# A change to a kernel

A Trainium2 kernel in raw Bass. Each change is traced through the code before it is run; then its result is given, and at the end why.

## The inputs

From the reference program:

~~~python
D_MODEL = 1024
BATCH = 1
SEQ = 512
DEPTH = 1
SSM_CH = 16
D_SSM = 512
SSM_GROUPS = D_SSM // SSM_CH
SSM_STATE = 64
N_HEADS = 8
HEAD_DIM = 64
D_ATTN = N_HEADS * HEAD_DIM
D_MIX = D_SSM + D_ATTN
IDX_HEADS = 8
IDX_DIM = 64
TOPK_MAX = 256
Q_BLOCK = 128
D_FF = 2816
CONV_W = 3
ROPE_THETA = 10000.0
EPS = 1e-6
D_IN_PROJ = D_SSM + 3 * D_ATTN + IDX_HEADS * IDX_DIM + IDX_DIM + IDX_HEADS
kernel_name = "hymba_s5_dsa_convffn_adaln"
~~~

The reference program's inputs, by name, type and shape:

~~~text
x: float32 [1, 512, 1024]
c: float32 [1, 1024]
positions: int32 [1, 512]
w_ada: float32 [1, 1024, 6144]
b_ada: float32 [1, 6144]
norm_mix: float32 [1, 1024]
w_in: float32 [1, 1024, 2632]
ssm_log_dt: float32 [1, 32]
ssm_a_re: float32 [1, 32, 64]
ssm_a_im: float32 [1, 32, 64]
ssm_b_re: float32 [1, 32, 64, 16]
ssm_b_im: float32 [1, 32, 64, 16]
ssm_c_re: float32 [1, 32, 16, 64]
ssm_c_im: float32 [1, 32, 16, 64]
ssm_d: float32 [1, 512]
ssm_w_glu: float32 [1, 512, 512]
ssm_b_glu: float32 [1, 512]
q_norm: float32 [1, 64]
k_norm: float32 [1, 64]
out_norm_ssm: float32 [1, 512]
out_norm_attn: float32 [1, 512]
w_out: float32 [1, 1024, 1024]
norm_ffn: float32 [1, 1024]
w_up: float32 [1, 1024, 5632]
conv_w: float32 [1, 3, 5632]
conv_b: float32 [1, 5632]
w_down: float32 [1, 2816, 1024]
~~~

## The kernel

This version passes the check below. Parts that the changes do not touch are left out, as marked.

~~~python
import math
from contextlib import ExitStack
import numpy as np
import concourse.bass as bass
from concourse import mybir
F32 = mybir.dt.float32
F32R = mybir.dt.float32r
I32 = mybir.dt.int32
ALU = mybir.AluOpType
ACT = mybir.ActivationFunctionType
AX = mybir.AxisListType.X
P = 128
SEQ, D_MODEL = 512, 1024
TT, KD = SEQ // P, D_MODEL // P
HEADS, HD = 8, 64
HALF = HD // 2
CH, GROUPS, STATE = 16, 32, 64
GP = GROUPS // 2
GH = GP // 2
NG = 2 * GH
CHUNK = 8
NCH = SEQ // CHUNK
# ... lines 23 to 50 left out
ADA_DVE = (8, 6)
X_BANKS = (6, 7, 4)
# ... lines 53 to 59 stand in the diff
S5_LAST_G = 21
GELU_AT = {17: 0, 20: 1}
ADA_STEPS = {21: 1, 22: 1, 23: 1, 24: 3, 25: 2, 26: 2, 27: 2}
# ... lines 63 to 72 stand in the diff
LO_DVE = U_GLU
def layer(nc, x, c, positions, w_ada, b_ada, norm_mix, w_in, ssm_log_dt, ssm_a_re, ssm_a_im, ssm_b_re,
          ssm_b_im, ssm_c_re, ssm_c_im, ssm_d, ssm_w_glu, ssm_b_glu, q_norm, k_norm, out_norm_ssm,
# ... lines 76 to 82 stand in the diff
        def sem(name):
            return ctx.enter_context(nc.semaphore(name))
        bank = [ctx.enter_context(nc.psum_tensor(f"bank{i}", [P, 512], F32)) for i in range(8)]
# ... lines 86 to 89 left out
        ident = sb("ident", [P, P])
# ... lines 91 to 97 left out
        wi = sb("wi", [P, TT, HEADS])
        stat = sb("stat", [P, 640])
        up32 = sb("up32", [P, 2, 512])
# ... lines 101 to 104 left out
        s5_mem = sb("s5_mem", [P, 8192])
        mixer = ExitStack()
        arena = sb("arena", [P, ARENA], stack=mixer)
        def cut(a, *shape):
            n = math.prod(shape)
            assert a + n <= ARENA
            v = arena[:, a:a + n]
            names = "abcd"[:len(shape)]
            if len(shape) == 1:
                return v
            return v.rearrange(f"p ({' '.join(names)}) -> p {' '.join(names)}",
                               **{k: s for k, s in zip(names, shape)})
# ... lines 117 to 125 left out
        bias = [cut(21160, P)] + score[1:]
        rope = cut(22440, 6, TT, HD)
# ... lines 128 to 134 stand in the diff
        ada_first_acc = cut(16384, 2, 2, 512)
        halves = [[cut(a, 2, D_MODEL) for a in (26024, 28072)],
                  [s5_mem[:, a:a + 2048].rearrange("p (k n) -> p k n", k=2) for a in (2048, 6144)],
                  [cut(a, 2, D_MODEL) for a in (0, 2048)], [cut(a, 2, D_MODEL) for a in (4096, 14336)]]
        ada_late = [halves[i] for i in (0, 1, 0, 0, 2, 3)]
        gate2_w = [cut(3072, 4, D_MODEL), cut(7168, 4, D_MODEL)]
        gate1_row, gate2_row = cut(13056, D_MODEL), cut(26024, D_MODEL)
# ... lines 142 to 155 stand in the diff
        turn_part = [cut(17408, 512), cut(17920, 512)]
        s5_p = cut(18688, 24, GP)
# ... lines 158 to 171 stand in the diff
        chunk_rows = xh[0:NCH, :, :].rearrange("c a n -> c (a n)")
        chunk_in = chunk_rows.rearrange("c (i n) -> c i n", i=CHUNK)
        group_in = xh[NCH:2 * NCH, :, :].rearrange("c a n -> c (a n)").rearrange("c (g m) -> c g m", g=GROUPS)
# ... lines 175 to 213 left out
        S = {n: sem(n) for n in (
# ... lines 215 to 222 left out
            "logit_ready", "prob_ready", "prob_turned", "prob_t_ready", "pv_done", "y_attn_ready", "u_loaded",
# ... lines 224 to 238 stand in the diff
        def unit_view(buf, n, *shape):
            k, m = shape
            return buf[:, slot(n), 0:k * m].rearrange("p (k m) -> p k m", k=k)
        def turned_state(E, link, half, part, spare):
            by_group = lambda v: v.rearrange("p (g c) -> p g c", g=GH)[:, :, 0:NCH - 1]
            gs = slice(GH * half, GH * (half + 1))
            a, b = (by_group(s5_t[half][:, r, :]) for r in range(2))
            e1, e2 = turn[:, 0, gs, 0:NCH - 1], turn[:, 1, gs, 0:NCH - 1]
            x, z = s5_x[half][:, part, :, 1:NCH], by_group(spare)
# ... lines 248 to 251 left out
        def source_of_v(E, link, half, part):
            gs = slice(GH * half, GH * (half + 1))
            vt, t1 = s5_vt[half], vt_part.rearrange("p (g j h) -> p g j h", g=GH, j=CHUNK)
# ... lines 255 to 263 left out
            else:
                link(E.tensor_tensor(t1, bi, pr, ALU.mult))
                E.tensor_tensor(vt[:, 1], vt[:, 1], t1, ALU.add).then_inc(S["vt_ready"], 1)
        block = ctx.enter_context(nc.Block())
        @block.sync
        def _(sp):
            def load(dst, src, s):
                sp.dma_start(dst, src).then_inc(S[s], 16)
            def unit(n, dst, src):
                if n >= 2:
                    sp.wait_ge(S["lo_ready"], n - 1)
                sp.dma_start(dst, src).then_inc(S[f"raw_loaded{slot(n)}"], 16)
# ... lines 276 to 290 left out
            for n0 in (U_QI, U_K, U_Q, U_U, U_V):
# ... lines 292 to 296 left out
                if n0 == U_QI:
                    sp.wait_ge(S["ada_acc_ready"], 1)
                    load(tail_raw, w_in_k[:, :, 2560:2560 + TAIL], "tail_raw")
                    for i, bsrc in enumerate((ssm_b_re, ssm_b_im)):
                        load(s5_b[:, i], bsrc[0].rearrange("(g q) p h -> (q p) g h", q=2), "s5_loaded")
                if n0 == U_K:
                    sp.wait_ge(S["x_t_ready"], KD)
                    for i, csrc in enumerate((ssm_c_re, ssm_c_im)):
                        for q in range(2):
                            load(c_rows[:, i, :, q, :], csrc[0].rearrange("(a g) h p -> (g h) a p", a=4), "c_rows_loaded")
                if n0 == U_V:
                    for t in range(TT):
                        sp.wait_ge(S["proj_read"], 12 + t + 1)
                        sp.dma_start(u_dram[t * P:(t + 1) * P, :], v_tok[:, t, :]).then_inc(S["u_stored"], 16)
            sp.wait_ge(S["c_t"], 1)
            sp.wait_ge(S["u_stored"], 16 * TT)
            load(chunk_rows, u_dram.rearrange("(c i) n -> c (i n)", i=CHUNK), "u_loaded")
            unit(U_GLU, unit_view(w_raw, U_GLU, 4, 512), ssm_w_glu[0].rearrange("(k p) n -> p k n", p=P))
            w_out_k = w_out[0].rearrange("(k p) n -> p k n", p=P)
            def out_unit(n):
# ... lines 317 to 333 stand in the diff
                load(y_ssm[:, :, ns], y_dram.rearrange("(a p) n -> p a n", p=P)[:, :, ns], f"y_loaded{half}")
            for half in range(2):
                for part in range(2):
                    sp.wait_ge(S[f"s5_state{half}{part}"], 1)
            sp.wait_ge(S["y_mm"], 2)
            later_ada(0, (0,))
            y_load(0)
            sp.wait_ge(S["y_mm"], 4)
# ... lines 342 to 344 left out
            load(gate1_row, b_ada[0, 2048:3072].partition_broadcast(P), "gate1_row")
            out_unit(1)
            sp.wait_ge(S["ada_used"], 1)
# ... lines 348 to 350 left out
            sp.wait_ge(S["ada_used"], 3)
            later_ada(3)
            out_unit(2)
            sp.wait_ge(S["y_attn_ready"], TT)
            later_ada(4)
            out_unit(3)
            sp.wait_ge(S["ada_used"], 4)
            later_ada(5)
            w_up_k = w_up[0].rearrange("(k p) (s n) -> p k s n", p=P, s=2)
            def up_units(j):
                for kh in range(2):
                    sp.wait_ge(S["lo_ready"], j * 2 + (U_UP + kh - 1))
# ... lines 363 to 367 left out
            sp.wait_ge(S["ada_used"], 6)
# ... lines 369 to 373 left out
            with sp.Fori(0, FT // 2 - 1, 2) as j:
                for i in range(2):
                    sp.wait_ge(S["lo_ready"], j + (U_DOWN + i - 1))
# ... lines 377 to 380 left out
            sp.wait_ge(S["lo_ready"], UNITS - 2)
# ... lines 382 to 386 left out
            for t in range(TT):
                for nb in range(2):
                    sp.wait_ge(S["sum_ready"], 2 * t + nb + 1)
                    sp.dma_start(out_rows[:, t, 512 * nb:512 * nb + 512], xh[:, t, 512 * nb:512 * nb + 512]
                                 ).then_inc(S["stored"], 16)
            sp.wait_ge(S["stored"], 16 * 2 * TT)
# ... lines 393 to 398 left out
        def _(pool):
            G = nc.gpsimd
            chain = [0]
            def link(ins):
                chain[0] += 1
                ins.then_inc(S["pool_chain"], 1)
                pool.wait_ge(S["pool_chain"], chain[0])
# ... lines 406 to 417 stand in the diff
            def future(t):
                pool.wait_ge(S["relu_used"], HEADS * t)
# ... lines 420 to 422 left out
            def weigh_lags(half):
                gs = slice(GH * half, GH * (half + 1))
                w = lag_w[half]
                t1 = up32[:].rearrange("p a n -> p (a n)").rearrange("p (g l h) -> p g l h", g=GH, l=CHUNK)
# ... lines 427 to 435 stand in the diff
                G.tensor_tensor(o_i, cr, ni, ALU.mult)
                link(G.tensor_tensor(t1, ci, pr, ALU.mult))
                G.tensor_tensor(o_i, o_i, t1, ALU.add).then_inc(S["lag_w_ready"], 1)
                pool.wait_ge(S["lag_w_ready"], half + 1)
            def turn_step(n):
                w1, w2, w3, w4, q1, q2 = (s5_p[:, i] for i in (20, 21, 22, 23, 4, 5))
                if n == 1:
                    pool.wait_ge(S["s5_params"], 1)
# ... lines 444 to 446 left out
                    G.tensor_copy(w3, s5_p[:, 17])
                    link(G.tensor_copy(w4, s5_p[:, 18]))
                t1, t2 = (v[:, 0:GP * n].rearrange("p (g c) -> p g c", g=GP) for v in turn_part)
                a_r, a_i = turn[:, 0, :, 0:n], turn[:, 1, :, 0:n]
                o_r, o_i = turn[:, 0, :, n:2 * n], turn[:, 1, :, n:2 * n]
                f_r, f_i = (v.unsqueeze(2).broadcast_to([P, GP, n]) for v in (w3, w4))
                G.tensor_tensor(o_r, a_r, f_r, ALU.mult)
                G.tensor_tensor(t1, a_i, f_i, ALU.mult)
                G.tensor_tensor(o_i, a_r, f_i, ALU.mult)
# ... lines 456 to 459 left out
                G.tensor_tensor(o_r, o_r, t1, ALU.subtract)
                ins = G.tensor_tensor(o_i, o_i, t2, ALU.add)
                if 2 * n == NCH:
                    ins.then_inc(S["turn_ready"], 1)
                    return
                G.tensor_tensor(w3, w1, w2, ALU.subtract)
# ... lines 466 to 472 stand in the diff
                    link(G.tensor_tensor(o_i, a_r, a_i, ALU.mult))
                    G.tensor_tensor(o_r, w1, w2, ALU.subtract)
                    link(G.tensor_tensor(o_i, o_i, o_i, ALU.add))
                lr, li = (vec_cols[:, a:a + GP] for a in (C_ARE, C_AIM))
                lb_r, lb_i, den, n1 = (s5_p[:, i] for i in (10, 11, 14, 15))
                pool.wait_ge(S["s5_sin"], 1)
                G.tensor_tensor(lb_r, mag, cos_t, ALU.mult)
                link(G.tensor_tensor(lb_i, mag, sin_t, ALU.mult))
# ... lines 481 to 484 left out
                link(G.tensor_tensor(n1, lb_r, ones[:, 0:GP], ALU.subtract))
# ... lines 486 to 493 left out
                for n in (1, 2, 4):
                    a_r, a_i = power[:, 0, 1:n + 1, :], power[:, 1, 1:n + 1, :]
                    b_r, b_i = (power[:, i, n, :].unsqueeze(1).broadcast_to([P, n, GP]) for i in range(2))
                    o_r, o_i = (power[:, i, n + 1:2 * n + 1, :] for i in range(2))
# ... lines 498 to 505 left out
                for j in range(CHUNK):
                    G.tensor_copy(power_back[:, :, j, :], power[:, :, CHUNK - 1 - j, :])
                pool.wait_ge(S["s5_loaded"], 32)
                pool.wait_ge(S["rot_ready"], 5)
                by_channel = lambda v: v.unsqueeze(2).broadcast_to([P, GP, CH])
                G.tensor_tensor(s5_bb[:, 0], s5_b[:, 0], by_channel(cf_r), ALU.mult)
                G.tensor_tensor(bb_part[0], s5_b[:, 1], by_channel(cf_i), ALU.mult)
                G.tensor_tensor(s5_bb[:, 1], s5_b[:, 0], by_channel(cf_i), ALU.mult)
                link(G.tensor_tensor(bb_part[1], s5_b[:, 1], by_channel(cf_r), ALU.mult))
                G.tensor_tensor(s5_bb[:, 0], s5_bb[:, 0], bb_part[0], ALU.subtract)
                G.tensor_tensor(s5_bb[:, 1], s5_bb[:, 1], bb_part[1], ALU.add).then_inc(S["s5_bb_ready"], 1)
                square(ur, ui, cos_t, sin_t)
                square(w3, w4, ur, ui)
                square(ur, ui, w3, w4)
                link(G.tensor_tensor(r8, mag, mag, ALU.mult))
                link(G.tensor_tensor(r8, r8, r8, ALU.mult))
# ... lines 522 to 542 stand in the diff
            turn_step(32)
            future(3)
            pool.wait_ge(S["turn_ready"], 1)
            pool.wait_ge(S["vt_ready"], 1)
            for part in range(3):
                source_of_v(G, link, 1, part)
            pool.wait_ge(S["rot_ready"], 9)
# ... lines 550 to 555 stand in the diff
            pool.wait_ge(S["s5_state10"], 1)
            pool.wait_ge(S["s5_state11"], 1)
# ... lines 558 to 571 left out
        def _(act):
            chain = [0]
            def link(ins):
                chain[0] += 1
                ins.then_inc(S["act_chain"], 1)
                act.wait_ge(S["act_chain"], chain[0])
# ... lines 578 to 583 left out
            def load(dst, src, s):
                act.dma_start(dst, src).then_inc(S[s], 16)
            rows = lambda v, n: v.rearrange("(a p) -> a p", a=n)
# ... lines 587 to 592 left out
            load(vec_rows[64:68, 0, :], rows(out_norm_ssm[0], 4), "rows_loaded")
            load(vec_rows[68:72, 0, :], rows(out_norm_attn[0], 4), "rows_loaded")
            load(vec_rows[0:88, 1, :], conv_w[0, 0:2, :].rearrange("j (a p) -> (j a) p", p=P), "rows_loaded")
            load(vec_rows[0:44, 2, :], rows(conv_w[0, 2, :], 44), "rows_loaded")
            load(vec_rows[44:88, 2, :], rows(conv_b[0], 44), "rows_loaded")
# ... lines 598 to 606 left out
            nc.scalar.activation(vec_cols[:], bank[4][:, 0:296], ACT.Copy).then_inc(S["vec_cols_ready"], 1)
            act.wait_ge(S["rstd_x_ready"], 1)
# ... lines 609 to 621 stand in the diff
                    act.dma_start(pos_i, positions[0].rearrange("(a p) -> p a", p=P), allow_slow_non_contiguous=True
                                  ).then_inc(S["pos_loaded"], 16)
                    load(inv_bc, inv_freq[0].partition_broadcast(P), "bc_loaded")
# ... lines 625 to 633 stand in the diff
                if k >= 2:
                    act.wait_ge(S["act_in_ready"], k - 1)
                nc.scalar.activation(up32[:, k % 2, :], bank[X_BANKS[k % 3]][:], ACT.Identity, scale=scale1[:, k:k + 1],
# ... lines 637 to 667 left out
            nc.scalar.activation(s5_p[:, 8:10], s5_p[:, 6:8], ACT.Sin).then_inc(S["s5_sin"], 1)
# ... lines 669 to 674 left out
            for r in range(2):
                for q in range(2):
                    hp = slice(64 * q, 64 * q + 64)
# ... lines 678 to 736 left out
            for t in range(2):
                act.wait_ge(S["v_mm"], t + 1)
# ... lines 739 to 742 left out
            for i in range(2):
                gs = slice(NG * i, NG * (i + 1))
                nc.scalar.activation(
                    group_in[:, gs, :].rearrange("c g (i h) -> c g i h", i=CHUNK),
                    chunk_in.rearrange("c i (g h) -> c g i h", g=GROUPS)[:, gs], ACT.Copy).then_inc(S["u_grouped"], 1)
            def s5(stage, half, part):
# ... lines 749 to 753 left out
                if stage == "glu":
# ... lines 755 to 758 left out
                    nc.scalar.activation(up32[:, t % 2, :], bank[6 + t % 2][:], ACT.Tanh, scale=0.5).then_inc(S["tanh_z"], 1)
                    return
                if stage == "values":
                    t = half
                    act.wait_ge(*((S["v_mm"], 3) if t == 2 else (S["weights_used"], U_V + 2)))
                    nc.scalar.activation(v_tok[:, t, :], bank[4 + t][:], ACT.Copy).then_inc(S["proj_read"], 1)
                    return
                for b in range(2):
                    i = 2 * part + b
                    src = bank[6 + b]
                    if stage == "V":
                        act.wait_ge(S["v_t"], 4 * half + i + 1)
                        nc.scalar.activation(s5_v[half][:, 2 * i:2 * i + 2],
                                             src[:].rearrange("p (g r n) -> p g r n", g=2, r=2), ACT.Copy
# ... lines 773 to 786 stand in the diff
                        g = GH * half + 4 * i
                        for q in range(2):
                            ins = nc.scalar.activation(
                                chunk_in.rearrange("c i (g q h) -> c q g i h", q=2, h=CH)[:, q, g:g + 4],
                                src[NCH * q:NCH * (q + 1), :].rearrange("c (g i h) -> c g i h", g=4, i=CHUNK), ACT.Copy)
                        ins.then_inc(S["y_read"], 1)
                if stage == "y":
                    ns = slice(256 * half, 256 * half + 256)
                    act.wait_ge(S["y_read"], 2 * half + 2)
                    act.dma_start(y_dram.rearrange("(c i) n -> c i n", i=CHUNK)[:, :, ns], chunk_in[:, :, ns]
                                  ).then_inc(S[f"y_stored{half}"], 16)
            def turned_probs(i):
                t = i // HEADS
# ... lines 800 to 826 left out
            for i in range(ATT_UNITS):
# ... lines 828 to 833 left out
                if i in GELU_AT:
                    half = GELU_AT[i]
                    ns = slice(256 * half, 256 * half + 256)
                    act.wait_ge(S[f"y_loaded{half}"], 16)
# ... lines 838 to 846 stand in the diff
            turned_probs(ATT_UNITS - 1)
# ... lines 848 to 897 left out
            def up_out(j):
# ... lines 899 to 914 left out
                for q in range(2):
                    act.wait_ge(S["ff32_ready"], j * 2 + (q + 1))
                    nc.scalar.activation(ff_hi[:, bass.ds(j * 2 + q, 1), :].rearrange("p a t -> p (a t)"),
                                         up32[:, q, :], ACT.Copy).then_inc(S["ff_hi_ready"], 1)
# ... lines 919 to 924 left out
        def _(dve):
            V = nc.vector
            count = {}
            def link(ins, s="dve_chain"):
                count[s] = count.get(s, 0) + 1
                ins.then_inc(S[s], 1)
                dve.wait_ge(S[s], count[s])
# ... lines 932 to 934 left out
            def signal(ins, s):
                count[s] = count.get(s, 0) + 1
                ins.then_inc(S[s], 1)
# ... lines 938 to 973 left out
            V.tensor_copy(vec_rows[32:32 + GP, 3, :].rearrange("g (q p) -> g q p", q=2),
                          dt_rows[32:32 + GP, :].unsqueeze(2).broadcast_to([GP, 2, 64])).then_inc(S["dt_spread"], 1)
            def ada(half, ks):
                for k in ks:
                    if k % 4 == 0:
                        dve.wait_ge(S[f"ada_first_loaded{2 * half + k // 4}"], 32)
                    dst, src = ada_first_acc[:, half], ada_first[:, half, k]
# ... lines 981 to 993 left out
            def late_ada(n, steps=range(4)):
                acc = ada_late_acc[n // 2]
                for k in steps:
                    src = ada_late[n][k // 2][:, k % 2, :] if n < 6 else gate2_w[n - 6][:, k, :]
# ... lines 998 to 1021 left out
            def split(k, s, ready):
                n = k
# ... lines 1024 to 1030 stand in the diff
            sin_t, cos_t = s5_p[:, 8], s5_p[:, 9]
            lb_r, lb_i, cf_r, cf_i, den, n1, n2, ur, ui, r8, w1, w2, w3, w4 = (s5_p[:, i] for i in range(10, 24))
            for k in range(KD):
# ... lines 1034 to 1036 left out
                elif k == 3:
# ... lines 1038 to 1042 left out
                    for i in range(2):
                        link(V.tensor_tensor(ang[:, :, HALF * i:HALF * (i + 1)], pos_f.unsqueeze(2).broadcast_to([P, TT, HALF]),
                                             inv_bc.unsqueeze(1).broadcast_to([P, TT, HALF]), ALU.mult))
# ... lines 1046 to 1115 left out
            def top_k(rounds, ending):
                for tiles in rounds:
                    dve.wait_ge(S["future_set"], tiles[-1])
                    after = [marked(V.max(top8[t % 2], score[t])) for t in tiles]
                    for n, t in enumerate(tiles):
                        dve.wait_ge(S["dve_chain"], after[n])
                        after[n] = marked(V.match_replace(score[t], top8[t % 2], score[t], TAKEN))
                    dve.wait_ge(S["dve_chain"], after[-1])
                for t in ending:
                    link(V.tensor_scalar(bias[t], score[t], TAKEN, MASK, ALU.not_equal, ALU.mult))
# ... lines 1126 to 1161 left out
            dve.wait_ge(S["s5_bb_ready"], 1)
            for part in range(3):
                source_of_v(V, link, 0, part)
            def logits(i):
                t = i // HEADS
# ... lines 1167 to 1169 left out
                signal(V.tensor_tensor_reduce(out=logit[:, i % LOGITS, 0:KEYS[t]], in0=bank[i % 2][:, 0:KEYS[t]], in1=bias[t],
                                              scale=q_scale[:, i:i + 1], scalar=3.0e38, op0=ALU.add, op1=ALU.min,
                                              accum_out=neg_max[:, i:i + 1]), "logit_ready")
            def heads_out(t):
                dve.wait_ge(S["pv_done"], HEADS * (t + 1))
                w = slice(HEADS * t, HEADS * (t + 1))
                link(V.reciprocal(rinv[:, w], psum_p[:, w]))
# ... lines 1177 to 1188 stand in the diff
                er, ei = flat(turn[:, 0, gs]), flat(turn[:, 1, gs])
                zr, zi = s5_z
                t1, t2 = s5_t[half][:, 0, :], s5_t[half][:, 1, :]
                if part == 0:
                    dve.wait_ge(S["turn_ready"], 1)
                    dve.wait_ge(S["state_mm"], half + 1)
# ... lines 1195 to 1200 left out
                    link(V.tensor_tensor(t2, sr, ei, ALU.mult), "state_read")
# ... lines 1202 to 1209 left out
                    link(V.tensor_tensor_scan(t2, fr, zi, 0.0, ALU.mult, ALU.add), "scanned")
# ... lines 1211 to 1217 left out
            def gated(t):
                dve.wait_ge(S["tanh_z"], t + 1)
                signal(V.scalar_tensor_tensor(y_ssm[:, t, :], up32[:, t % 2, :], 1.0, y_ssm[:, t, :], ALU.add, ALU.mult),
                       "glu_read")
            def mix_lo(k, b):
                dve.wait_ge(S["mix_t_read"], k + 1)
                signal(V.scalar_tensor_tensor(act_lo[:, k, :], bank[b][:], vec_cols[:, C_NSSM + k:C_NSSM + k + 1],
                                              act_hi[:, k, :].bitcast(F32), ALU.mult, ALU.subtract), "mix_in")
            def norm_y(w, y, scale):
# ... lines 1227 to 1230 left out
                    link(V.tensor_scalar(rstd_y[:, ws], rstd_y[:, ws], scale, None, ALU.mult))
# ... lines 1232 to 1237 stand in the diff
                logits(i + 1)
                for j in (i, i + 1):
# ... lines 1240 to 1242 left out
                    top_k(*top_k_rounds(j))
                    if j in (HEADS + 2, 2 * HEADS + 2, 3 * HEADS + 2):
# ... lines 1245 to 1253 stand in the diff
                            g_lo(0)
                            g_lo(1)
                        elif stage == "glu" and back == 2:
                            gated(half)
                    for _ in range(ADA_STEPS.get(j, 0)):
# ... lines 1259 to 1271 left out
            dve.wait_ge(S["gate1_sum"], 1)
            dve.wait_ge(S["gate1_row"], 16)
            for nb in range(2):
                ns = slice(512 * nb, 512 * nb + 512)
                link(V.tensor_tensor(gate1_row[:, ns], bank[4 + nb][:], gate1_row[:, ns], ALU.add), "gate1_read")
# ... lines 1277 to 1361 left out
            dve.wait_ge(S["gate2_row"], 16)
# ... lines 1363 to 1377 left out
        def _(pe):
            T = nc.tensor
# ... lines 1380 to 1507 left out
            def score_pair(pair):
# ... lines 1509 to 1521 left out
                T.matmul(a, qi_lo[up, g, ts], ki_hi[up, ks], start=False, stop=True).then_inc(S["score_mm"], 1)
                T.matmul(b, qi_lo[down, g, ts], ki_hi[down, ks], start=False, stop=True).then_inc(S["score_mm"], 1)
# ... lines 1524 to 1550 left out
            for t in range(2):
                values_product(bank[6 + t][:], t, 1).then_inc(S["v_mm"], 1)
                turn_head(t + 1, "rot_ready", 5, rot_q)
            turn_head(3, "rot_ready", 5, rot_q)
            def logits(i):
                t, h = i // HEADS, i % HEADS
                hp = slice(64 * (h % 2), 64 * (h % 2) + 64)
# ... lines 1558 to 1580 left out
            def s5(stage, half, part):
# ... lines 1582 to 1608 left out
                if stage == "values":
                    t = half
                    pe.wait_ge(S["proj_read"], 16 + t - 1)
                    for kh in range(2):
# ... lines 1613 to 1615 left out
                        elif kh:
                            ins.then_inc(S["v_mm"], 1)
                    return
                if stage == "V":
                    if part:
                        pe.wait_ge(S["v_ready"], b0 + 2)
                    else:
                        pe.wait_ge(S["vt_ready"], half + 1)
                        if half:
                            pe.wait_ge(S["v_ready"], 4)
                        else:
                            pe.wait_ge(S["proj_read"], 20)
                    for g in range(4 * part, 4 * part + 4):
                        for r in range(2):
                            ins = flip(bank[6 + g % 4 // 2][:, ((g % 2) * 2 + r) * P:((g % 2) * 2 + r + 1) * P],
                                       s5_vt[half][:, r, g].rearrange("p j h -> p (j h)"))
                        if g % 2:
# ... lines 1633 to 1650 stand in the diff
                            ins = T.matmul(bank[6 + r][hp, (g // 2) * NCH:(g // 2 + 1) * NCH],
# ... lines 1652 to 1670 stand in the diff
                    if half:
                        pe.wait_ge(S["y_read"], 2)
                    else:
                        pe.wait_ge(S["state_read"], 2)
# ... lines 1675 to 1687 stand in the diff
            pe.wait_ge(S["proj_read"], 16)
# ... lines 1689 to 1694 left out
            def keep_busy(i):
                T.matmul(bank[2 + i % 2][:], ident[:], k_t[:, 0, :], start=True, stop=True)
# ... lines 1697 to 1741 left out
            ins.then_inc(S["gate1_sum"], 1)
# ... lines 1743 to 1756 left out
            pe.wait_ge(S["gate1_read"], 2)
# ... lines 1758 to 1891 left out
~~~

## The check

Each version is built for the chip and then run in the instruction-level simulator with its race detector on. The run must end, and the outputs must be finite and agree with the reference within bounds. A version can fail by a data race, a semaphore race, a deadlock, NaN or inf, wrong values, a read of memory that it has not written, or a refusal by the build. The simulator fills memory that was never written with NaN and refuses most reads of bytes that still belong to an earlier tile.

## Change 1, to the kernel above

~~~diff
--- before.py
+++ after.py
@@ -53,7 +53,7 @@
 COLS = {U_U: 0, U_Q: 512, U_K: 1024, U_V: 1536, U_QI: 2048}
 ATT_UNITS = TT * HEADS
 S5_AT = {0: ("values", 2, 0), 1: ("values", 3, 0), 2: ("V", 0, 0), 3: ("V", 0, 1), 4: ("V", 1, 0), 5: ("V", 1, 1),
-         6: ("u", 0, 0), 7: ("lags", 0, 0), 10: ("lags", 1, 0), 11: ("states", 0, 0), 12: ("u", 1, 0), 13: ("states", 1, 0),
+         6: ("lags", 0, 0), 7: ("u", 0, 0), 8: ("u", 1, 0), 9: ("states", 0, 0), 11: ("states", 1, 0),
          14: ("y", 0, 0), 15: ("y", 1, 0), 18: ("g", 0, 0), 20: ("g", 1, 0),
          21: ("glu", 0, 0), 22: ("glu", 1, 0), 23: ("glu", 2, 0), 24: ("glu", 3, 0)}
 LAST_Y = 15
@@ -63,10 +63,12 @@
 GATE2_AT = {1: (0, 1, 2), 2: (0,), 3: (0, 1, 2), 4: (0,)}
 GATE2_SUM = 8
 SQUARE_AT = {20: (0,), 22: (1,), 24: (4,), 25: (5,), 26: (6,), 27: (7,), 28: (2,)}
-ROUNDS = {**{i: 2 for i in range(8)}, **{i: 4 for i in range(8, 12)}, 16: 3, 17: 3, 18: 2, 19: 1, 20: 2, 21: 2, 22: 2, 23: 1}
+AHEAD = (1, 1, 1)
+ROUNDS = {**{i: (1, 1) for i in (0, 1, 2, 4, 5)}, 3: (1, 1, 2, 2, 2), 6: (1, 2), 7: (2, 2),
+          8: (2, 2, 2), 9: (2, 2), 10: (2, 2, 2), 11: (2, 2),
+          **{i: (3, 3) for i in range(13, 18)}, **{i: (3,) for i in range(18, 24)}}
 def top_k_rounds(i):
-    t = i // HEADS + 1
-    return ((t,),) * ROUNDS.get(i, 0), ((t,) if i < 24 and i % HEADS == 7 else ())
+    return [(t,) for t in ROUNDS.get(i, ())], ((i // HEADS + 1,) if i < 24 and i % HEADS == 7 else ())
 KEEP_BUSY = (*range(8, 24, 2), 28, 30)
 OUT_BANK = ((0, 1, 2, 3), (4, 5, 6, 7))
 LOGITS = 3
@@ -76,7 +78,6 @@
           out_norm_attn, w_out, norm_ffn, w_up, conv_w, conv_b, w_down, inv_freq, out):
     u_dram = nc.dram_tensor("u_dram", (SEQ, 512), F32, kind="Internal").ap()
     y_dram = nc.dram_tensor("y_dram", (SEQ, 512), F32, kind="Internal").ap()
-    lag_dram = nc.dram_tensor("lag_dram", (CH, GROUPS, 2 * CHUNK - 1, CH), F32, kind="Internal").ap()
     with ExitStack() as ctx:
         def sb(name, shape, dt=F32, stack=ctx):
             return stack.enter_context(nc.sbuf_tensor(name, shape, dt))
@@ -128,7 +129,7 @@
         vec_rows = cut(18432, 4, P)
         tail_t = cut(17408, 512)[0:TAIL]
         ki_w = cut(19616, TT, TAIL)
-        d_eye = cut(25000, GP, CH)[0:2 * CH]
+        d_eye = cut(25000, 2, GH, 2, CH)[P - 2 * CH:P]
         b_glu_row = cut(25512, 512)[0:1]
         square_at = [up32[:].rearrange("p a n -> p (a n)"), cut(18944, D_MODEL)]
         ada_first = cut(0, 2, KD, 2, 512)
@@ -142,14 +143,14 @@
         ada_late_acc = [cut(a, D_MODEL) for a in (12032, 21288, 22440, 25000)]
         logit = cut(10240, LOGITS, 512)
         prob, prob_t = cut(14336, 2, 512), cut(15360, 2, 512)
-        lag_w = [cut(16384, 2, GH, CHUNK + 1, CH), cut(12032, 2, GH, CHUNK + 1, CH)]
+        lag_w = [cut(a, 2, GH, CHUNK, CH) for a in (16384, 12032)]
         turn = cut(8192, 2, GP, NCH)
         s5_b, s5_c = cut(21288, 2, GP, CH), cut(21800, 2, GP, CH)
         power = cut(19072, 2, CHUNK + 1, GP)
         power_neg = cut(22312, CHUNK, GP)
         power_back = cut(19360, 2, CHUNK, GP)
         s5_bb = cut(22440, 2, GP, CH)
-        bb_part = [cut(18432, GP, CH), cut(25256, GP, CH)]
+        bb_part = [cut(18432, GP, CH), cut(23976, GP, CH)]
         vt_part = up32[:].rearrange("p a n -> p (a n)")
         pre_q = cut(26024, TT, 512)
         squared = cut(28072, TT, 512)
@@ -158,14 +159,13 @@
         scan_r = cut(23464, GH, NCH)
         s5_v = [s5_mem[:, a:a + 2048].rearrange("p (g r n) -> p g r n", g=GH, r=2) for a in (0, 2048)]
         s5_vt = [cut(a, 2, GH, CHUNK, CH) for a in (26024, 28072)]
-        s5_m = [cut(a, NG, P) for a in (26024, 28072)]
-        s5_u = [v.rearrange("p (g n) -> p g n", g=NG) for v in (s5_mem[:, 4096:5120], up32[:].rearrange("p a n -> p (a n)"))]
+        s5_m = [cut(a, CHUNK, NG, CH) for a in (26024, 28072)]
+        s5_u = [v.rearrange("p (g n) -> p g n", g=NG) for v in (s5_mem[:, 4096:5120], cut(23976, 1024))]
         s5_z = [cut(21288, 512), cut(22952, 512)]
-        lags = [cut(a, GH, CHUNK, CH)[0:2 * CH] for a in (26024, 28072)]
+        lags = cut(22440, 2, GH, 2, CH)
         c_rows = xh[:, 0:2, :].rearrange("p t n -> p (t n)")[:, 0:1024].rearrange(
             "p (r a q n) -> p r a q n", r=2, a=4, q=2)
         s5_x = [s5_mem[:, a:a + 1024].rearrange("p (r g c) -> p r g c", r=2, g=GH) for a in (5120, 6144)]
-        bb_diag = cut(23976, 2, GP, 2 * CH)
         state_part = cut(7680, 512)
         s5_t = [cut(6656, 2, 512), s5_mem[:, 7168:8192].rearrange("p (r n) -> p r n", r=2)]
         square_to = [cut(a, 512) for a in (18688, 19200)]
@@ -224,15 +224,15 @@
             "u_grouped", "s5_loaded", "c_rows_loaded", "lag_w_ready", "turn_ready", "ada_sums_read",
             "gate2_ready", "bb_ready", "index_hi_ready", "rstd_h_ready", "mod2_ready", "hn_t", "hn_even",
             "hn_read", "c_t", "c_t_read", "s5_angle",
-            "s5_sin", "scanned", "s5_params", "vt_ready", "v_t", "v_ready", "lag_mm", "lags_ready", "lags_stored",
-            "zeros_stored", "m_loaded", "zero_ready", "lag_d_added", "u_t", "u_t_read", "state_mm",
+            "s5_sin", "scanned", "s5_params", "vt_ready", "v_t", "v_ready", "lag_mm", "lags_ready",
+            "m_loaded", "m_zero", "u_t", "u_t_read", "state_mm",
             "state_read", "s5_state00", "s5_state01", "s5_state10", "s5_state11", "y_mm", "y_read", "y_stored0", "y_stored1", "y_loaded0", "y_loaded1", "gelu_ready", "g_t",
             "g_t_read", "glu_in", "glu_mm", "tanh_z", "glu_read", "ss_y_ready", "yn_ready", "mix_t",
             "mix_t_read", "mix_in", "out_mm", "h_ready", "ss_h_ready", "hn_ready", "mlp_in", "up_mm",
             "tap_ready", "conv_read", "conv_ready", "gelu_up", "ff32_ready", "ff_hi_ready", "ff_lo_ready",
             "down_mm", "sum_ready", "stored", "dve_chain", "act_chain", "pool_chain",
             "d_loaded", "x_again", "b_rows_loaded", "vec_cols_ready", "tail_raw", "tail_hi", "tail_lo", "tail_mm",
-            "gate1_sum", "gate1_read", "bb_zero", "x_zero", "s5_bb_ready", "v_mm", "gate1_row", "gate2_row",
+            "gate1_sum", "gate1_read", "x_zero", "s5_bb_ready", "v_mm", "gate1_row", "gate2_row",
         )}
         def slot(n):
             return (n + 1) % 2
@@ -317,17 +317,12 @@
                 unit(U_OUT + n, unit_view(w_raw, U_OUT + n, 4, 512),
                      w_out_k[:, 4 * (n % 2):4 * (n % 2) + 4, 512 * (n // 2):512 * (n // 2) + 512])
             out_unit(0)
-            sp.wait_ge(S["zeros_stored"], 32)
+            sp.wait_ge(S["lags_ready"], 2)
+            sp.wait_ge(S["m_zero"], 2)
             for half in range(2):
-                sp.wait_ge(S["lag_d_added"], 2 * half + 2)
-                gs = slice(NG * half, NG * (half + 1))
-                for q in range(2):
-                    sp.dma_start(lag_dram[:, gs].rearrange("c (g q) l h -> c q g l h", q=2)[:, q, :, CHUNK - 1:, :],
-                                 lags[half][CH * q:CH * q + CH]).then_inc(S["lags_stored"], 16)
-                sp.wait_ge(S["lags_stored"], 32 * (half + 1))
-                for j in range(CHUNK):
-                    load(s5_m[half][CH * j:CH * (j + 1)].rearrange("p g (l h) -> p g l h", l=CHUNK),
-                         lag_dram[:, gs, CHUNK - 1 - j:2 * CHUNK - 1 - j, :], "m_loaded")
+                for i in range(CHUNK):
+                    n = CH * (i + 1)
+                    load(s5_m[half][0:n, i], lags[P - n:P, half].rearrange("p g q h -> p (g q) h"), "m_loaded")
             def y_load(half):
                 ns = slice(256 * half, 256 * half + 256)
                 sp.wait_ge(S[f"y_stored{half}"], 16)
@@ -406,12 +401,10 @@
             def lo(slot, width=UNIT):
                 nc.gpsimd.tensor_tensor(w_lo[:, slot, 0:width], w_raw[:, slot, 0:width],
                                         w_hi[:, slot, 0:width].bitcast(F32), ALU.subtract).then_inc(S["lo_ready"], 1)
-            nc.gpsimd.memset(s5_mem[:, 0:2048], 0.0).then_inc(S["zero_ready"], 1)
             link(nc.gpsimd.memset(ident[:], 0.0))
             nc.gpsimd.affine_select(out=ident[:], in_=ident[:], compare_op=ALU.not_equal, fill=1.0, base=0,
                                     pattern=[[-1, P]], channel_multiplier=1).then_inc(S["ident_ready"], 1)
             nc.gpsimd.memset(ones[:], 1.0).then_inc(S["ones_ready"], 1)
-            nc.gpsimd.memset(bb_diag, 0.0).then_inc(S["bb_zero"], 1)
             link(nc.gpsimd.memset(bias[0], 0.0))
             link(nc.gpsimd.affine_select(out=bias[0], in_=bias[0], compare_op=ALU.is_ge, fill=MASK, base=0,
                                          pattern=[[-1, P]], channel_multiplier=1))
@@ -427,9 +420,7 @@
                 spread = lambda v: v.rearrange("p l g -> p g l").unsqueeze(3).broadcast_to([P, GH, CHUNK, CH])
                 cr, ci = (s5_c[:, i, gs].unsqueeze(2).broadcast_to([P, GH, CHUNK, CH]) for i in range(2))
                 pr, pi, ni = (spread(v[:, :, gs]) for v in (power[:, 0, 1:, :], power[:, 1, 1:, :], power_neg))
-                o_r, o_i = w[:, 0, :, 1:, :], w[:, 1, :, 1:, :]
-                G.tensor_copy(w[:, 0, :, 0, :], s5_c[:, 0, gs])
-                G.tensor_copy(w[:, 1, :, 0, :], s5_c[:, 1, gs])
+                o_r, o_i = w[:, 0], w[:, 1]
                 G.tensor_tensor(o_r, cr, pr, ALU.mult)
                 link(G.tensor_tensor(t1, ci, pi, ALU.mult))
                 link(G.tensor_tensor(o_r, o_r, t1, ALU.add))
@@ -466,7 +457,7 @@
                 link(G.tensor_tensor(w4, q1, q1, ALU.add))
             def s5_rest():
                 cf_r, cf_i, ur, ui, r8, w1, w2, w3, w4 = (s5_p[:, i] for i in (12, 13, 17, 18, 19, 20, 21, 22, 23))
-                mag, sin_t, cos_t, mask = s5_p[:, 1], s5_p[:, 8], s5_p[:, 9], s5_p[0:2 * CH, 2]
+                mag, sin_t, cos_t = s5_p[:, 1], s5_p[:, 8], s5_p[:, 9]
                 def square(o_r, o_i, a_r, a_i):
                     G.tensor_tensor(w1, a_r, a_r, ALU.mult)
                     G.tensor_tensor(w2, a_i, a_i, ALU.mult)
@@ -522,21 +513,17 @@
                 G.tensor_tensor(power_neg, power[:, 1, 1:, :], power[:, 1, 1:, :], ALU.subtract)
                 link(G.tensor_tensor(r8, r8, r8, ALU.mult))
                 G.tensor_tensor(power_neg, power_neg, power[:, 1, 1:, :], ALU.subtract).then_inc(S["s5_params"], 1)
-            def s5_diagonals():
-                mask = s5_p[0:2 * CH, 2]
-                pool.wait_ge(S["d_loaded"], 32)
-                pool.wait_ge(S["s5_bb_ready"], 1)
-                link(G.tensor_tensor(mask, ident[0:2 * CH, 0:CH], ident[0:2 * CH, CH:2 * CH], ALU.add))
-                for q in range(2):
-                    hp = slice(64 * q, 64 * q + 64)
-                    link(G.tensor_copy(bb_diag[hp, :, :, CH * q:CH * q + CH], s5_bb[hp]))
-                G.tensor_tensor(d_eye, d_eye, mask.unsqueeze(1).broadcast_to([2 * CH, GP, CH]), ALU.mult
+            def skip_diagonals():
+                pool.wait_ge(S["d_loaded"], 16)
+                d_rows = d_eye.rearrange("p b g q h -> p (b g q) h")
+                mask = ident[P - 2 * CH:P, P - CH:P]
+                G.tensor_tensor(d_rows, d_rows, mask.unsqueeze(1).broadcast_to([2 * CH, GROUPS, CH]), ALU.mult
                                 ).then_inc(S["bb_ready"], 1)
                 pool.wait_ge(S["bb_ready"], 1)
             s5_rest()
             for n in (1, 2, 4, 8):
                 turn_step(n)
-            s5_diagonals()
+            skip_diagonals()
             future(1)
             turn_step(16)
             future(2)
@@ -550,6 +537,9 @@
             pool.wait_ge(S["turned_ready"], 13)
             pool.wait_ge(S["vt_ready"], 2)
             weigh_lags(0)
+            pool.wait_ge(S["lag_mm"], 1)
+            for half in range(2):
+                G.memset(s5_m[half][:, 0:CHUNK - 1].rearrange("p i g h -> p (i g h)"), 0.0).then_inc(S["m_zero"], 1)
             weigh_lags(1)
             pool.wait_ge(S["scanned"], 1)
             turned_state(G, link, 0, 1, state_part)
@@ -609,13 +599,7 @@
             for t in range(TT):
                 nc.scalar.activation(xh[:, t, :], xh[:, t, :], ACT.Copy, scale=rstd_x[:, t:t + 1]
                                      ).then_inc(S["xn_ready"], 1)
-            act.wait_ge(S["zero_ready"], 1)
-            for i in range(2):
-                act.dma_start(lag_dram[:, NG * i:NG * (i + 1), 0:CHUNK - 1, :],
-                              s5_mem[0:CH, 0:NG * (CHUNK - 1) * CH].rearrange("p (g l h) -> p g l h", g=NG, l=CHUNK - 1)
-                              ).then_inc(S["zeros_stored"], 16)
             hi(U_QI)
-            act.wait_ge(S["zeros_stored"], 32)
             for k in range(KD):
                 if k == 4:
                     hi(U_QI + 1)
@@ -625,9 +609,7 @@
                     load(gq_bc, q_norm[0].partition_broadcast(P), "bc_loaded")
                     load(gk_bc, k_norm[0].partition_broadcast(P), "bc_loaded")
                     load(b_glu_row, ssm_b_glu, "b_rows_loaded")
-                    for q in range(2):
-                        load(d_eye[CH * q:CH * q + CH],
-                             ssm_d[0].rearrange("(g q h) -> q g h", q=2, h=CH)[q].partition_broadcast(CH), "d_loaded")
+                    load(d_eye.rearrange("p b g q h -> p (b g q h)"), ssm_d[0].partition_broadcast(2 * CH), "d_loaded")
                 if k % 4 == 0:
                     act.wait_ge(S["mod1_ready"], k // 4 + 1)
                 act.wait_ge(S["x_t_ready"], k + 1)
@@ -773,14 +755,11 @@
                                              ).then_inc(S["v_ready"], 1)
                     elif stage == "u":
                         act.wait_ge(S["u_t"], 2 * half + i + 1)
-                        if half and i == 0:
-                            act.wait_ge(S["lag_w_ready"], 2)
                         nc.scalar.activation(s5_u[half][:, 8 * i:8 * i + 8], src[:].rearrange("p (g n) -> p g n", g=8),
                                              ACT.Copy).then_inc(S["u_t_read"], 1)
                     elif stage == "lags":
-                        act.wait_ge(S["lag_mm"], 2 * half + i + 1)
-                        nc.scalar.activation(lags[half][:, 4 * i:4 * i + 4],
-                                             src[0:2 * CH, :].rearrange("p (g l h) -> p g l h", g=4, l=CHUNK),
+                        act.wait_ge(S["lag_mm"], 1)
+                        nc.scalar.activation(lags[:, :, :, i, :], src[:, 0:256].rearrange("p (b g h) -> p b g h", b=2, g=GH),
                                              ACT.Copy).then_inc(S["lags_ready"], 1)
                     elif stage == "y":
                         act.wait_ge(S["y_mm"], 2 * half + i + 1)
@@ -838,9 +817,9 @@
                     nc.scalar.activation(y_ssm[:, :, ns], y_ssm[:, :, ns], ACT.Gelu_apprx_tanh).then_inc(S["gelu_ready"], 1)
                 if i in S5_AT:
                     s5(*S5_AT[i])
-                if i == 3:
+                if i == 9:
                     hi(U_GLU)
-                if i == 5:
+                if i == 13:
                     hi(U_OUT)
                 for n in SQUARE_AT.get(i, ()):
                     square_y(n)
@@ -1024,7 +1003,6 @@
                 dve.wait_ge(S[s], n + 1)
                 signal(V.tensor_tensor(act_lo[:, k, :], up32[:, n % 2, :], act_hi[:, k, :].bitcast(F32), ALU.subtract),
                        ready)
-            dve.wait_ge(S["zeros_stored"], 32)
             lr, li, ldt = (vec_cols[:, a:a + GP] for a in (C_ARE, C_AIM, C_LDT))
             dt_, mag, th, cth, kk, k1, tc, ts, snt, cst = (s5_p[:, i] for i in range(10))
             ang_s, ang_c = s5_p[:, 6], s5_p[:, 7]
@@ -1177,12 +1155,6 @@
                 signal(V.tensor_tensor(y_attn[:, t, :].rearrange("p (h d) -> p h d", h=HEADS),
                                        bank[4 + t % 2][:].rearrange("p (h d) -> p h d", h=HEADS),
                                        rinv[:, w].unsqueeze(2).broadcast_to([P, HEADS, HD]), ALU.mult), "y_attn_ready")
-            def add_d(half):
-                for i in range(2):
-                    dve.wait_ge(S["lags_ready"], 2 * half + i + 1)
-                    g = 4 * i
-                    signal(V.tensor_tensor(lags[half][:, g:g + 4, 0, :], lags[half][:, g:g + 4, 0, :],
-                                           d_eye[:, GH * half + g:GH * half + g + 4, :], ALU.add), "lag_d_added")
             def scan(half, part):
                 gs = slice(GH * half, GH * (half + 1))
                 flat = lambda v: v.rearrange("p g c -> p (g c)")
@@ -1232,6 +1204,7 @@
                 for t in range(TT):
                     signal(V.tensor_scalar(y[:, t, :], y[:, t, :], rstd_y[:, 4 * w + t:4 * w + t + 1], None, ALU.mult),
                            "yn_ready")
+            top_k([(t,) for t in AHEAD], ())
             ada_at = [0]
             for i in range(0, ATT_UNITS, 2):
                 logits(i)
@@ -1245,9 +1218,7 @@
                         heads_out(i // HEADS - 1)
                     for back in (1, 2):
                         stage, half, part = S5_AT.get(j - back, ("none", 0, 0))
-                        if stage == "lags" and back == 1:
-                            add_d(half)
-                        elif stage == "states" and back == 1:
+                        if stage == "states" and back == 1:
                             for step in range(3):
                                 scan(half, step)
                         elif stage == "g" and back == 1 and half == 0:
@@ -1633,18 +1604,16 @@
                             ins.then_inc(S["v_t"], 1)
                 elif stage == "u":
                     pe.wait_ge(S["u_grouped"], 2)
-                    pe.wait_ge(S["v_ready"], 8)
-                    if half:
-                        pe.wait_ge(S["state_read"], 1)
+                    pe.wait_ge(*((S["lags_ready"], 2), (S["u_t_read"], 2))[half])
                     for g in range(NG):
                         ins = flip(bank[6 + g // 8][:, (g % 8) * NCH:(g % 8 + 1) * NCH], group_in[:, NG * half + g, :],
                                    NCH, NCH)
                         if g % 8 == 7:
                             ins.then_inc(S["u_t"], 1)
                 elif stage == "states":
-                    pe.wait_ge(S["u_t_read"], 2 * half + 2)
-                    if half == 0:
-                        pe.wait_ge(S["lags_ready"], 4)
+                    pe.wait_ge(S["u_t_read"], 4)
+                    if half:
+                        pe.wait_ge(S["state_read"], 1)
                     for g in range(NG):
                         hp = slice(64 * (g % 2), 64 * (g % 2) + 64)
                         for r in range(2):
@@ -1652,19 +1621,22 @@
                                            s5_v[half][:, g // 2, r, hp], s5_u[half][:, g, :], start=True, stop=True)
                     ins.then_inc(S["state_mm"], 1)
                 elif stage == "lags":
+                    pe.wait_ge(S["bb_ready"], 1)
+                    pe.wait_ge(S["v_ready"], 8)
+                    rows = slice(P - 2 * CH, P)
+                    for q in range(2):
+                        T.matmul(bank[6 + q][:, 0:256].rearrange("p (b g h) -> p b g h", b=2, g=GH), ident[rows, :],
+                                 d_eye[:, :, :, q, :], start=True, stop=False)
+                    for g in range(GP):
+                        for r in range(2):
+                            for q in range(2):
+                                hp = slice(64 * q, 64 * q + 64)
+                                ins = T.matmul(bank[6 + q][:, CH * g:CH * g + CH],
+                                               s5_vt[g // GH][hp, r, g % GH].rearrange("p j h -> p (j h)"),
+                                               s5_c[hp, r, g, :], start=False, stop=(g == GP - 1 and r == 1))
+                    ins.then_inc(S["lag_mm"], 1)
+                else:
                     pe.wait_ge(S["lag_w_ready"], half + 1)
-                    pe.wait_ge(S["bb_ready"], 1)
-                    pe.wait_ge(*((S["u_t_read"], 2), (S["lags_ready"], 2))[half])
-                    for g in range(GH):
-                        for r in range(2):
-                            ins = T.matmul(bank[6 + g // 4][0:2 * CH, (g % 4) * P:(g % 4 + 1) * P],
-                                           bb_diag[:, r, GH * half + g, :],
-                                           lag_w[half][:, r, g, 0:CHUNK, :].rearrange("p l h -> p (l h)"),
-                                           start=(r == 0), stop=(r == 1))
-                        if g % 4 == 3:
-                            ins.then_inc(S["lag_mm"], 1)
-                else:
-                    pe.wait_ge(S["lags_ready"], 2 * half + 2)
                     pe.wait_ge(S["m_loaded"], 16 * CHUNK * (half + 1))
                     for r in range(2):
                         pe.wait_ge(S[f"s5_state{half}{r}"], 1)
@@ -1675,13 +1647,13 @@
                     for g in range(GH):
                         o = bank[6 + g // 4][:, (g % 4) * P:(g % 4 + 1) * P]
                         for q in range(2):
-                            T.matmul(o[NCH * q:NCH * (q + 1)], s5_u[half][:, 2 * g + q, :], s5_m[half][:, 2 * g + q, :],
-                                     start=True, stop=False)
+                            T.matmul(o[NCH * q:NCH * (q + 1)].rearrange("c (i h) -> c i h", i=CHUNK),
+                                     s5_u[half][:, 2 * g + q, :], s5_m[half][:, :, 2 * g + q, :], start=True, stop=False)
                         for r in range(2):
                             for q in range(2):
                                 hp = slice(64 * q, 64 * q + 64)
                                 ins = T.matmul(o[hp], s5_x[half][hp, r, g, :],
-                                               lag_w[half][hp, r, g, 1:, :].rearrange("p l h -> p (l h)"),
+                                               lag_w[half][hp, r, g].rearrange("p l h -> p (l h)"),
                                                start=False, stop=(r == 1))
                         if g % 4 == 3:
                             ins.then_inc(S["y_mm"], 1)
~~~

### Trace

1. In diff order:
- S5_AT slots move; lags become one stage.
- ROUNDS becomes tuples, with AHEAD.
- lag_dram goes.
- d_eye, lag_w, bb_part[1], s5_m, s5_u[1] and lags get new places or shapes; bb_diag goes.
- Semaphores: m_zero is added; lag_d_added, lags_stored, zeros_stored, zero_ready and bb_zero go.
- SP loads s5_m from SBUF lags.
- Pool: two memsets go, lag_w has 8 entries, skip_diagonals replaces s5_diagonals, s5_m is zeroed.
- ACT: the zero stores go, there is one d_eye load, the lags copy changes, hi(U_GLU) and hi(U_OUT) move.
- DVE: a wait and add_d go, AHEAD rounds come first.
- PE: waits in u and states change, lags and y matmuls are new.

2. Do the rounds still total the same? The old table gives tile 1 8*2=16, tile 2 4*4=16, tile 3 3+3+2+1+2+2+2+1=16. New tile 1: AHEAD 3, five slots of 2 make 13, slot 3 adds 2, slot 6 adds 1: 16. Tile 2: 3 at slot 3, 1 at 6, 2 at 7, then 3+2+3+2: 16. Tile 3: slots 13..17 give 10, 18..23 give 6: 16. Endings stay at 7, 15, 23, after each tile's last round. `dve.wait_ge(S["future_set"], tiles[-1])` guards the earlier tiles. AHEAD needs future(1), which follows skip_diagonals on Pool; the printed lines there need d_loaded and values made before attention. Equal counts, no printed cycle.

3. Are the rearranged buffers disjoint? d_eye has 2*8*2*16=512 columns, 25000..25512, ending where b_glu_row starts. bb_part[1] is 23976..24232, inside the old bb_diag span 23976..25000, and s5_u[1] fills that same span. lags is 22440..22952, over s5_bb. s5_m is 8*16*16=2048, over s5_vt as before. lag_w shrinks from 2304 to 2048. Earlier users of 25256..25512 may stand in left-out lines; the printed names show none.

4. Can ACT overwrite s5_bb with lags too early? ACT waits lag_mm 1; PE waits v_ready 8 before those matmuls. Reaching 8 needs V of half 1, which waits `vt_ready` 2, the Pool's last source_of_v increment. Pool first waits vt_ready 1, DVE's half. Both readers are finished. s5_u[1] after bb_part[1] closes by the same chain.

5. Does the d term land on the right rows? mask is ident[96:128, 112:128], one only where row is 112+c. d_rows keeps d on partitions 112..127. The load broadcasts d in order (b g q h), group 2*(8b+g)+q, matching the pair layout. Pool inputs and output all start at partition 96. The matmul takes ident[96:128,:] as stationary with K=32, M=128, so output row m receives d_eye row m, zero below 112. Rows 112..127 are j=7, power 0, which is lag 0.

6. Is accumulation correct? Bank 6 (q=0) and bank 7 (q=1) each get one start=True matmul over columns 0:256. The Trainium skill's PSUM page says that it clears the bank's bits and sets those of its columns. Small matmuls with start=False write 16g..16g+15; g=0 gives 0..15, g=7 gives 112..127, g=15 gives 240..255. All add. Each bank has one open group. K=32 at row 96 is followed by K=64 at row 0 in bank 6, and by row 64 in bank 7. The same page warns of different row tiles of one tiling mode writing one bank together; here the tile sizes differ, and for that the skill does not say. It remains a small hardware risk.

7. Is the arithmetic right? The removed w index 0 copied s5_c for both parts, and both parts were summed, so s5_c[1] already carries its sign. The new product sums s5_c[r] times vt[r] over 64 states of q: Re(C·B·power(7-j)), as wanted. lags partitions 16j.. hold lag 7-j. For i=0, n=16 loads rows 112..127, lag 0. For i=3, n=64 loads 64..127 into 0..63, so block 0 has lag 3. For i=7, n=128 loads everything. Blocks j>i must be zero: the memset covers i=0..6, and i=7 needs none.

8. Is zeroing ordered? Pool waits lag_mm 1, after PE has read s5_vt. SP waits `lags_ready` 2 and `m_zero` 2 before any load. Each memset increments once. The i=7 area is written only after lags_ready, itself after lag_mm.

9. Can PE's half-0 wait for m_loaded 128 be met by half-1 loads? Sixteen loads now issue together, with sizes of 16 to 128 partitions. The DMA page says completion is not FIFO, so half 1's small loads could supply increments before half 0's i=7 lands. The old form also let half 1's loads issue before PE's slot 14 wait, since lag_d_added 4 depended only on slot 10, so that total was not fenced either. The window widens, however. SP issues all sixteen once slot 6 is done and Pool has zeroed, while PE waits at slot 14 for two scanned states too, so landing first is likely. A semaphore-race report stays possible.

10. Do bank 6/7 hand-overs hold? lags follow v_ready 8. u half 0 follows lags_ready 2, u half 1 u_t_read 2, states half 0 u_t_read 4. states half 1 waits state_read 1; scan signals once per half, as y half 0's wait for 2 implies. y half 0 waits state_read 2, y half 1 y_read 2. Slots 9, 11, 14, 15 precede no producer: scans run at DVE slots 10 and 12.

11. Is lag_w available to y? The y branch now has `lag_w_ready`, half+1. weigh_lags uses all eight powers 1..8, no leading entry, and PE reads the full tile, consistent. Its up32 scratch no longer collides with s5_u[1], so the removed ACT wait had only that purpose. The later up32 write, the glu Tanh at slot 21, follows y_mm, hence lag_w_ready 2.

12. Do removed waits leave a gap? zeros_stored guarded the memset zeros and their two DMAs, all gone. s5_p overlaps vec_rows, so DVE needs vec_cols_ready before its writes; that wait would be in left-out lines. PE's first s5_c read is behind ACT's v_ready increments; the s5_c writer is left out.

13. Does moving hi(U_GLU) to slot 9 and hi(U_OUT) to 13 block anyone? SP's out_unit(0) needs lo only through U_GLU-1, so lags loads are not held by it. Pool's lo for U_GLU stands in left-out lines, behind its printed waits for s5_state10 and s5_state11, so it comes after slot 9.

14. The forecast is a pass. The riskiest new access is PE's read of s5_m, closed by m_zero, lags_ready and m_loaded. The remaining risk is the shared m_loaded count.

Verdict before the run: it passes the check (chance of passing: 70 in 100).

### Result

The version failed with a semaphore race.

~~~text
SemaphoreRace: PE (I-4162) waits for semaphore $186 m_loaded >= 128, which can be met by SP (I-109) (incremented it to 16), SP (I-110) (incremented it to 32), SP (I-111) (incremented it to 48), SP (I-112) (incremented it to 64), SP (I-113) (incremented it to 80), SP (I-114) (incremented it to 96), SP (I-115) (incremented it to 112), SP (I-116) (incremented it to 128) and also by SP (I-117) (incremented it to 144), SP (I-118) (incremented it to 160), SP (I-119) (incremented it to 176), SP (I-120) (incremented it to 192), SP (I-121) (incremented it to 208), SP (I-122) (incremented it to 224), SP (I-123) (incremented it to 240), SP (I-124) (incremented it to 256): on hardware the wait may pass after either.
~~~

## Trying a fix

Step 9 found it: PE's half-0 wait for `m_loaded` at 128 counts I-109 to I-116, yet I-117 to I-124, half 1's loads, can supply those increments, being issued without a fence. Each half needs its own semaphore; that leaves all sixteen loads free to issue together.

~~~diff
--- before.py
+++ after.py
@@ -226,5 +226,5 @@
             "hn_read", "c_t", "c_t_read", "s5_angle",
             "s5_sin", "scanned", "s5_params", "vt_ready", "v_t", "v_ready", "lag_mm", "lags_ready",
-            "m_loaded", "m_zero", "u_t", "u_t_read", "state_mm",
+            "m_loaded0", "m_loaded1", "m_zero", "u_t", "u_t_read", "state_mm",
             "state_read", "s5_state00", "s5_state01", "s5_state10", "s5_state11", "y_mm", "y_read", "y_stored0", "y_stored1", "y_loaded0", "y_loaded1", "gelu_ready", "g_t",
             "g_t_read", "glu_in", "glu_mm", "tanh_z", "glu_read", "ss_y_ready", "yn_ready", "mix_t",
@@ -323,5 +323,5 @@
                 for i in range(CHUNK):
                     n = CH * (i + 1)
-                    load(s5_m[half][0:n, i], lags[P - n:P, half].rearrange("p g q h -> p (g q) h"), "m_loaded")
+                    load(s5_m[half][0:n, i], lags[P - n:P, half].rearrange("p g q h -> p (g q) h"), f"m_loaded{half}")
             def y_load(half):
                 ns = slice(256 * half, 256 * half + 256)
@@ -1638,5 +1638,5 @@
                 else:
                     pe.wait_ge(S["lag_w_ready"], half + 1)
-                    pe.wait_ge(S["m_loaded"], 16 * CHUNK * (half + 1))
+                    pe.wait_ge(S[f"m_loaded{half}"], 16 * CHUNK)
                     for r in range(2):
                         pe.wait_ge(S[f"s5_state{half}{r}"], 1)
~~~

Each semaphore receives exactly eight increments of 16, so 128 means that all of one half has landed and no later load can stand in. One name is added where the change removed five and added `m_zero`, so the number of semaphores stays below that of the passing kernel. The risk left is a second fault hidden behind this one: a left-out use of `m_loaded`, a buffer overlap, or values from the new lags accumulation, whose printed indices agree. Chance of passing: 84 in 100.

The patched version passed the check.

The run confirms that one semaphore per half closes the race; it shows no second fault behind it. The patched version was not run on a chip. The patch cures the fault: each PE wait now takes all eight loads of its own half. It adds no order and keeps the change whole, with all sixteen loads still free to overlap, at the price of one more semaphore. The try said that each half needs its own semaphore, which is too strict: an SP wait for `m_loaded` at 128 between the two batches would also close the race, but would give up the overlap of the halves.

## Why change 1 failed

Among DMA increments of 16 like these, one that a wait does not count is safe only when it is ordered after the wait or after the increments that it counts. Before the change, `sp.wait_ge(S["lags_stored"], 32 * (half + 1))` gave the second order. The Trainium skill's DMA page gives the chip's reason: engines finish independently, so one can run ahead while another still lacks data, and PE could read an unfinished `s5_m[0]`, though timing may hide it.

The trace in hindsight. Step 9 asked the right question and then played the answer down. It said of the old form that "that total was not fenced either", looking only at `lag_d_added`. It skipped the removed `sp.wait_ge(S["lags_stored"], 32 * (half + 1))`. For half 1 that waits for 64, counting two stores issued after half 0's eight loads. Stores and loads alike have 16 rows on each side, so each likely spreads over all 16 engines. By the DMA page a strongly ordered increment lands only after that engine's earlier writes, so with that spread half 0's loads were finished before half 1's began. The diff deletes this fence.

The step also used "landing first is likely" as if timing were order. Its own remark that completion is not FIFO already gave the race, yet it was left as a possible report and the forecast stayed a pass. Step 14 lists the shared count as a risk but also calls PE's read of `s5_m` closed by `m_loaded`, which is false for half 0.

Step 6 was wrong to set its row-tile case outside the PSUM page. That page also quotes a guide by which different row tiles cannot access one PSUM bank at the same time and software must keep them apart, and the quoted sentence is not limited to one tiling mode. In bank 6 the K=32 matmul at row 96 and the first K=64 matmul at row 0 are such tiles, and no wait stands between them. The pair stands unchanged in the patched version.

To carry over. When a change removes a wait that stood between two batches of increments on one semaphore, check whether a wait for the first batch's total can now be met by the second batch's increments. It cannot go wrong where those are ordered after that wait, or after the increments that it counts. Likely arrival times do not close that question.
